# A change to a kernel

A Trainium2 kernel in Tile. Each change is traced through the code before it is run; then its result is given, and at the end why.

## The inputs

From the reference program:

~~~python
D_MODEL = 1024
BATCH = 1
SEQ = 1024
DEPTH = 1
DEC_BATCH = 8
DEC_SEQ = 1
PAST_LEN = 2048
PAGE_SIZE = 128
N_MEM = 256
SB_HEADS = 8
SB_HEAD_DIM = 64
SB_WIDTH = SB_HEADS * SB_HEAD_DIM
SB_BIAS_INIT = -6.0
CONV_WIDTH = D_MODEL // 2
CONV_K = 3
XA_HEADS = 4
XA_HEAD_DIM = D_MODEL // 8
XA_WIDTH = XA_HEADS * XA_HEAD_DIM
D_FF = 4 * D_MODEL
Q_BLOCK = 128
N_BRANCH = 3
RMS_EPS = 1e-6
IN_COLS = 3 * SB_WIDTH + 3 * CONV_WIDTH + XA_WIDTH
IN_SPLITS = tuple(np.cumsum([SB_WIDTH, SB_WIDTH, SB_WIDTH, CONV_WIDTH, CONV_WIDTH, CONV_WIDTH])[:].tolist())
kernel_name = 'stickbreak_shortconv_memxattn_hybrid_step'
_drawn_inputs = setup_inputs
def setup_inputs(seed: int = 0) -> dict:
    key = jax.random.key(seed)
    ks = jax.random.split(key, 32)
    n_pages = PAST_LEN // PAGE_SIZE
    n_phys = (DEC_BATCH * n_pages * 5) // 4
    nrm = lambda k, shp, s: jax.random.normal(k, shp, jnp.float32) * s
    gain = lambda k: 1.0 + nrm(k, (DEPTH, D_MODEL), 0.05)
    page_table = jax.random.permutation(ks[7], n_phys)[:DEC_BATCH * n_pages].reshape(DEC_BATCH, n_pages).astype(jnp.int32)
    return {
        'x_prompt': nrm(ks[0], (BATCH, SEQ, D_MODEL), 1.0),
        'x_sample': nrm(ks[1], (DEC_BATCH, DEC_SEQ, D_MODEL), 1.0),
        'mem_prompt': nrm(ks[2], (BATCH, N_MEM, D_MODEL), 1.0),
        'cache_k_pages': nrm(ks[3], (DEPTH, n_phys, PAGE_SIZE, SB_HEADS, SB_HEAD_DIM), 1.0),
        'cache_v_pages': nrm(ks[4], (DEPTH, n_phys, PAGE_SIZE, SB_HEADS, SB_HEAD_DIM), 1.0),
        'page_table': page_table,
        'cache_mem_k': nrm(ks[5], (DEPTH, DEC_BATCH, N_MEM, XA_HEADS, XA_HEAD_DIM), 1.0),
        'cache_mem_v': nrm(ks[6], (DEPTH, DEC_BATCH, N_MEM, XA_HEADS, XA_HEAD_DIM), 1.0),
        'state_conv': nrm(ks[8], (DEPTH, DEC_BATCH, CONV_K - 1, CONV_WIDTH), 1.0),
        'g_mix_pre': gain(ks[9]),
        'w_in': nrm(ks[10], (DEPTH, D_MODEL, IN_COLS), D_MODEL ** -0.5),
        'b_sb': SB_BIAS_INIT + nrm(ks[25], (DEPTH, SB_HEADS), 0.1),
        'w_conv': nrm(ks[11], (DEPTH, CONV_K, CONV_WIDTH), CONV_K ** -0.5),
        'g_mem': gain(ks[12]),
        'w_mem_kv': nrm(ks[13], (DEPTH, D_MODEL, 2 * XA_WIDTH), D_MODEL ** -0.5),
        'w_gate': nrm(ks[14], (DEPTH, D_MODEL, N_BRANCH * D_MODEL), D_MODEL ** -0.5),
        'b_gate': nrm(ks[15], (DEPTH, N_BRANCH * D_MODEL), 0.1),
        'w_sb_o': nrm(ks[16], (DEPTH, SB_WIDTH, D_MODEL), SB_WIDTH ** -0.5),
        'w_conv_o': nrm(ks[17], (DEPTH, CONV_WIDTH, D_MODEL), CONV_WIDTH ** -0.5),
        'w_xa_o': nrm(ks[18], (DEPTH, XA_WIDTH, D_MODEL), XA_WIDTH ** -0.5),
        'w_o': nrm(ks[19], (DEPTH, D_MODEL, D_MODEL), D_MODEL ** -0.5),
        'g_mix_post': gain(ks[20]),
        'g_ffn_pre': gain(ks[21]),
        'w_up': nrm(ks[22], (DEPTH, D_MODEL, D_FF), D_MODEL ** -0.5),
        'w_down': nrm(ks[23], (DEPTH, D_FF, D_MODEL), D_FF ** -0.5),
        'g_ffn_post': gain(ks[24]),
    }
def setup_inputs(seed=0):
    import zlib
    import numpy as np
    out = dict(_drawn_inputs(seed))
    spreads = {}
    factors = {'b_sb': 8.0}
    for name, (base, spread) in spreads.items():
        noise = np.random.default_rng([zlib.crc32(name.encode()), seed]).standard_normal(out[name].shape)
        drawn = base * np.exp(spread * noise) if base else spread * noise
        out[name] = __import__('jax').numpy.asarray(drawn.astype(out[name].dtype))
    for name, factor in factors.items():
        out[name] = (out[name] * factor).astype(out[name].dtype)
    return out
~~~

## The kernel

This version passes the check below. Parts that the changes do not touch are left out, as marked.

~~~python
import heapq
from contextlib import ExitStack
import concourse.bass as bass
import concourse.tile as tile
from concourse import mybir
from concourse.masks import make_identity
F32 = mybir.dt.float32
F32R = mybir.dt.float32r
BF16 = mybir.dt.bfloat16
I32 = mybir.dt.int32
AF = mybir.ActivationFunctionType
ALU = mybir.AluOpType
AX = mybir.AxisListType
PSUM = bass.MemoryType.PSUM
DRAM = bass.MemoryType.DRAM
P = 128
D = 1024
KT = D // P
S = 1024
NB = 8
NT = S + NB
CHUNKS = ((0, 384), (384, 384), (768, 264))
# ... lines 23 to 25 left out
NMEM = 256
NPG = 16
EPS = 1e-6
XSC = 128.0 ** -0.5
NEG = -2.0 ** 100
G_POST, G_PRE, G_FFN, B_GATE, W_CONV, G_MIX, G_MEM = 0, 8, 16, 24, 48, 60, 68
def body(ctx, tc, I, O):
# ... lines 33 to 40 left out
    cmv = I["cache_mem_v"][0].rearrange("b (t p) h d -> b p t (h d)", p=P)
# ... lines 42 to 57 left out
    def pool(stack, name, bufs=1, **kw):
        return stack.enter_context(tc.tile_pool(name=name, bufs=bufs, reuse_waits="tile", **kw))
    nc.scalar.preload_act_table_set("natural_log_exp_and_others")
    dram = ctx.enter_context(tc.tile_pool(name="dram", bufs=1, space=DRAM))
# ... lines 62 to 64 left out
    qscr = dram.tile([2, NB, 512], F32, name="qscr")
    dscr = dram.tile([2, NB, 512], F32, name="dscr")
# ... lines 67 to 70 left out
    mkscr = dram.tile([4, P, 2, NMEM], F32, name="mkscr")
    mvscr = dram.tile([4, P, 2, 2, P], F32, name="mvscr")
    const = ctx.enter_context(tc.tile_pool(name="const", bufs=1))
    act = ctx.enter_context(tc.tile_pool(name="act", bufs=1))
    wp = ctx.enter_context(tc.tile_pool(name="wp", bufs=2))
# ... lines 76 to 83 left out
    ones_r = const.tile([P, P], F32R, name="ones_r")
    nc.vector.memset(ones_r.bitcast(F32), 1.0)
# ... lines 86 to 92 left out
    ptab = const.tile([1, NB * NPG], I32, name="ptab")
    def tok_rows(p, s, t0, rows):
        return p[t0:t0 + rows] if t0 < S else s[t0 - S:t0 - S + rows]
    def split(hi, lo, src, scale=None):
        if scale is None:
            nc.scalar.copy(out=hi, in_=src)
            nc.vector.tensor_tensor(out=lo, in0=src, in1=hi.bitcast(F32), op=ALU.subtract)
        else:
            nc.scalar.mul(out=hi, in_=src, mul=scale)
            nc.vector.scalar_tensor_tensor(out=lo, in0=src, scalar=scale, in1=hi.bitcast(F32),
                                           op0=ALU.mult, op1=ALU.subtract)
    def weights(src, pl=None, tag="w"):
        pl = pl or wp
        kt, n = src.shape[1], src.shape[2]
        assert kt * n == 1024
        raw = pl.tile([P, kt, n], F32, name=tag + "r")
        hi = pl.tile([P, kt, n], F32R, name=tag + "h")
        lo = pl.tile([P, kt, n], F32R, name=tag + "l")
        nc.sync.dma_start(out=raw, in_=src)
        split(hi, lo, raw)
        return hi, lo
    def wview(w, c0, n, k0=0, k1=None):
        return w.rearrange("(k p) n -> p k n", p=P)[:, k0:k1, c0:c0 + n]
# ... lines 116 to 122 left out
    def newton(r, v, t):
        nc.vector.tensor_tensor(out=t, in0=r, in1=r, op=ALU.mult)
        nc.vector.tensor_tensor(out=t, in0=t, in1=v, op=ALU.mult)
        nc.vector.tensor_scalar(out=t, in0=t, scalar1=-0.5, scalar2=1.5, op0=ALU.mult, op1=ALU.add)
        nc.vector.tensor_tensor(out=r, in0=r, in1=t, op=ALU.mult)
    class Stream:
        def __init__(self):
            self.t, self.seq, self.events, self.units, self.done = 0.0, 0, [], [], {"f"}
            self.cur = None
        def at(self, dt, fn):
# ... lines 133 to 142 stand in the diff
                    d = next(gen)
                except StopIteration:
                    return
                if isinstance(d, str):
                    self.when(d, step)
                else:
                    self.at(d, step)
            self.at(dt, step)
        def add(self, name, wfn, body):
            self.units.append((name, wfn, body))
        def _unit(self):
            if self.cur is None:
                if not self.units:
                    return None
                name, wfn, body = self.units.pop(0)
                wv = self.pre if self.pre is not None else wfn()
# ... lines 159 to 165 stand in the diff
        def _fire(self):
            while self.events and self.events[0][0] <= self.t:
                heapq.heappop(self.events)[2]()
        def run(self, stop=None):
            while True:
# ... lines 171 to 181 left out
                except StopIteration:
                    self.done.add(u[0])
                    self.cur = None
        def until(self, name):
            self.run(lambda: name in self.done)
    S_ = Stream()
    def cost(n):
        return 3 * n / 2.4
    def gemm(pp, xh, xl, evac, tag="g", order=range(NC)):
        def body(wv, nxt):
            nxt()
            for c in order:
                c0, cn = CHUNKS[c]
                ps = pp.tile([P, 512], F32, name=tag)[:, :cn]
# ... lines 196 to 206 stand in the diff
    pg = pool(pab, "ps_g", 2, space=PSUM)
    pf = ExitStack()
    sp_ = pool(pf, "fill", 6)
# ... lines 210 to 212 left out
    dp = pool(patt, "dec", 1)
    kvp = pool(patt, "kv", 3)
    z = dp.tile([P, NPG, NB * 8], F32, name="z")
    w = dp.tile([P, NPG, NB * 8], F32, name="w")
    xs = dp.tile([P, 2, NB * 4], F32, name="xs")
    xw = dp.tile([P, 2, NB * 4], F32, name="xw")
    def small(shape, dt=F32, name="sm"):
        return sp_.tile(shape, dt, name=name, tag="sm")
# ... lines 221 to 223 left out
    def norm_rows(src, rows):
        xt = np_.tile([P, D], F32, name="xt", bufs=6)
        nc.sync.dma_start(out=xt[:rows], in_=src)
        junk = np_.tile([P, D], F32, name="junk", bufs=1)
        ss = np_.tile([P, 3], F32, name="ss", bufs=6)[:rows]
        v, r, t = ss[:, 0:1], ss[:, 1:2], ss[:, 2:3]
        nc.scalar.activation(out=junk[:rows], in_=xt[:rows], func=AF.Square, accum_out=v)
        nc.vector.tensor_scalar(out=v, in0=v, scalar1=1.0 / D, scalar2=EPS, op0=ALU.mult, op1=ALU.add)
        nc.scalar.activation(out=r, in_=v, func=AF.Ln)
        nc.scalar.activation(out=r, in_=r, func=AF.Exp, scale=-0.5)
        newton(r, v, t)
        nc.vector.tensor_scalar(out=xt[:rows], in0=xt[:rows], scalar1=r, scalar2=None, op0=ALU.mult)
        return xt
    def norm_col(tiles, gcol, dh, dl, k):
# ... lines 238 to 245 left out
        nc.scalar.activation(out=dh[:, k], in_=zt[:, :n], func=AF.Copy, scale=g)
        nc.vector.scalar_tensor_tensor(out=dl[:, k], in0=zt[:, :n], scalar=g, in1=dh[:, k].bitcast(F32),
                                       op0=ALU.mult, op1=ALU.subtract)
# ... lines 249 to 258 left out
    nc.gpsimd.dma_start(out=ptab, in_=I["page_table"].rearrange("b n -> (b n)").unsqueeze(0))
# ... lines 260 to 262 left out
    memh = np1.tile([P, KT, NMEM], F32R, name="memh")
    meml = np1.tile([P, KT, NMEM], F32R, name="meml")
    for k in range(KT):
        norm_col(mem_rows, G_MEM, memh, meml, k)
    def norm_x():
        for c in (2, 0, 1):
# ... lines 269 to 273 left out
            S_.done.add(f"x{c}")
# ... lines 275 to 278 left out
        pt = p1.tile([P, 4, P], F32, name="f")
# ... lines 280 to 282 left out
    def mem_k(h):
        def body(wv, nxt):
            nxt()
            ps = pg.tile([P, 512], F32, name="g")[:, :NMEM]
            for k in range(KT):
                mm3(ps, wv[0][:, k], wv[1][:, k], memh[:, k], meml[:, k], k == 0, k == KT - 1)
                yield cost(NMEM)
            kf = np_.tile([P, NMEM], F32, name="mkf")
            nc.scalar.copy(out=kf, in_=ps)
# ... lines 292 to 297 stand in the diff
                    nc.tensor.transpose(out=pt[:, t], in_=kf[:, t * P:t * P + P], identity=ident)
                ko = np_.tile([P, 2, P], F32, name="mko")
                nc.vector.tensor_copy(out=ko, in_=pt[:, :2])
                nc.sync.dma_start(out=mk_prompt[:, h * P:(h + 1) * P].rearrange("(t p) d -> p t d", p=P), in_=ko)
            S_.at(1800, lambda: S_.when("f", late))
        return body
    mvps = {}
    def mem_v(hp, k0):
        def body(wv, nxt):
# ... lines 307 to 309 left out
            for k in range(4):
                for t in range(2):
                    ts = slice(t * P, t * P + P)
                    mm3(mvps[hp][t], memh[:, k0 + k, ts], meml[:, k0 + k, ts], wv[0][:, k], wv[1][:, k],
# ... lines 314 to 317 left out
            for t in range(2):
                vo = np_.tile([P, 256], F32, name="mvo")
                nc.scalar.copy(out=vo, in_=mvps[hp][t])
                nc.sync.dma_start(out=mv_prompt[t * P:t * P + P, hp * 256:hp * 256 + 256], in_=vo)
                mv = np_.tile([P, 2, 256], F32R, name="mv")
                split(mv[:, 0], mv[:, 1], vo)
                for i in range(2):
                    nc.sync.dma_start(out=mvscr[2 * hp:2 * hp + 2, :, i, t].rearrange("h p c -> p h c"),
# ... lines 326 to 331 stand in the diff
        nc.vector.tensor_copy(out=r, in_=pt[:NB, 0])
        nc.sync.dma_start(out=dst, in_=r)
    def qproj(pr):
        def ev(c, cs, ps):
            ts = slice(cs.start, min(cs.stop, S))
            n = ts.stop - ts.start
            qh, ql = small([P, 384], F32R, "qh")[:, :n], small([P, 384], F32R, "ql")[:, :n]
            split(qh, ql, ps[:, :n], 0.125)
            for i, t in enumerate((qh, ql)):
                nc.sync.dma_start(out=qhl[2 * pr:2 * pr + 2, i, :, ts], in_=t.bitcast(F32))
            if cs.stop > S:
                qd = small([P, NB], name="qd")
                nc.scalar.mul(out=qd, in_=ps[:, n:], mul=0.125)
                S_.at(2500, lambda: S_.when("f", lambda: rows_out(qd, qscr[0, :, P * pr:P * pr + P])))
        return gemm(pg, xh, xl, ev, order=(2, 0, 1))
    def kproj(pr):
        def ev(c, cs, ps):
            ts = slice(cs.start, min(cs.stop, S))
            n = ts.stop - ts.start
            kf = small([P, 384], name="kf")[:, :cs.stop - cs.start]
            nc.scalar.copy(out=kf, in_=ps)
            kh, kl = small([P, 384], F32R, "kh")[:, :n], small([P, 384], F32R, "kl")[:, :n]
# ... lines 354 to 359 stand in the diff
                for i, (o, rows) in enumerate(TILES[c]):
                    nc.tensor.transpose(out=pt[:rows, i], in_=kf[:, o:o + rows], identity=ident)
                m = n // P
                nc.vector.tensor_copy(out=ko[:, :m], in_=pt[:, :m])
                kc = slice(P * pr, P * pr + P)
                nc.sync.dma_start(out=k_prompt[ts, kc].rearrange("(t p) d -> p t d", p=P), in_=ko[:, :m])
                if m < len(TILES[c]):
                    nc.vector.tensor_copy(out=ko[:NB, m], in_=pt[:NB, m])
                    nc.sync.dma_start(out=k_sample[:, kc], in_=ko[:NB, m])
            S_.at(2500, lambda: S_.when("f", late))
        return gemm(pg, xh, xl, ev, order=(2, 0, 1))
    def vproj(half):
        cs = slice(half * 256, half * 256 + 256)
        def body(wv, nxt):
            wv, wb = wv
            nxt()
            ps = {}
            def acc(t, k0):
                c, o = t // 3, (t % 3) * P
                rows = P if t < 8 else NB
                wt = wb if k0 else wv
# ... lines 381 to 384 left out
            def ev(t):
                rows = P if t < 8 else NB
                vf = small([P, 256], name="vf")
                nc.scalar.copy(out=vf[:rows], in_=ps[t][:rows])
                nc.sync.dma_start(out=tok_rows(v_prompt, v_sample, t * P, rows)[:, cs], in_=vf[:rows])
                if t < 8:
                    vt = small([P, 384], F32R, name="vt").bitcast(F32)
                    vt = wk.tile([P, 2, 4, 64], F32R, name="vt", tag="th")
                    split(vt[:, :, 0:4:3], vt[:, :, 1:3], vf.rearrange("p (a e d) -> p a e d", e=2, d=64))
                    nc.sync.dma_start(out=vscr[4 * half:4 * half + 4, :, t].rearrange("h p c -> p h c"),
                                      in_=vt.bitcast(F32).rearrange("p a f d -> p (a f d)").rearrange("p (h c) -> p h c", h=4))
            for t in range(0, 8, 2):
                for i in (t, t + 1):
                    ps[i] = pg.tile([P, 512], F32, name="g")[:, :256]
                    yield from acc(i, 0)
                if t == 6:
                    ps[8] = p1.tile([P, 512], F32, name="f")[:, :256]
                    S_.done.discard("f")
                    yield from acc(8, 0)
                for i in (t, t + 1):
                    yield from acc(i, 4)
                    ev(i)
            yield from acc(8, 4)
            ev(8)
            S_.done.add("f")
        return body
    def gates(t):
        def ev(c, cs, ps):
            lg = small([P, 384], name="lg")[:, :cs.stop - cs.start]
            nc.scalar.activation(out=lg, in_=ps, func=AF.Identity, bias=vecs[:, B_GATE + t:B_GATE + t + 1])
            nc.sync.dma_start(out=lgscr[t][:, cs], in_=lg)
        return gemm(pg, xh, xl, ev)
    def xproj(h):
        def ev(c, cs, ps):
            ts = slice(cs.start, min(cs.stop, S))
            n = ts.stop - ts.start
            qh, ql = small([P, 384], F32R, "qh")[:, :n], small([P, 384], F32R, "ql")[:, :n]
            split(qh, ql, ps[:, :n])
            for i, t in enumerate((qh, ql)):
                nc.sync.dma_start(out=xqs[h, :, i, ts], in_=t.bitcast(F32))
            if cs.stop > S:
                qd = small([P, NB], name="qd")
                nc.scalar.copy(out=qd, in_=ps[:, n:])
                S_.at(2500, lambda: S_.when("f", lambda: rows_out(qd, qscr[1, :, P * h:P * h + P])))
        return gemm(pg, xh, xl, ev)
    def add_gemm(name, src, body):
        S_.add(name, lambda: weights(src), body)
    conv_t = {}
    def conv(f, part):
        def ev(c, cs, ps):
            if part == 0:
                if c == 0:
                    conv_t["cx"] = cp.tile([P, 2 + NT], F32, name="cx", bufs=1)
                    conv_t["cv"] = cp.tile([P, NT], F32, name="cv", bufs=1)
                    nc.gpsimd.memset(conv_t["cx"][:, 0:2], 0.0)
                nc.scalar.copy(out=conv_t["cx"][:, 2 + cs.start:2 + cs.stop], in_=ps)
                return
            cx, cv = conv_t["cx"], conv_t["cv"]
            if part == 1:
                o = cx[:, 2 + cs.start:2 + cs.stop]
                nc.vector.tensor_tensor(out=o, in0=ps, in1=o, op=ALU.mult)
# ... lines 446 to 448 left out
            nc.vector.tensor_tensor(out=cv[:, cs], in0=ps, in1=cv[:, cs], op=ALU.mult)
            if c == NC - 1:
                nc.sync.dma_start(out=yscr[4 + f], in_=cv)
        def taps(cx, cv):
            wc = [vecs[:, W_CONV + 4 * i + f:W_CONV + 4 * i + f + 1] for i in range(3)]
            o = cv[:, :S]
            nc.scalar.activation(out=o, in_=cx[:, 0:S], func=AF.Copy, scale=wc[0])
            for i in (1, 2):
                nc.vector.scalar_tensor_tensor(out=o, in0=cx[:, i:i + S], scalar=wc[i], in1=o,
                                               op0=ALU.mult, op1=ALU.add)
            o = cv[:, S:NT]
            sv = stT[:, f].rearrange("p (b i) -> p b i", i=2)
            nc.vector.tensor_scalar(out=o, in0=sv[:, :, 0], scalar1=wc[0], scalar2=None, op0=ALU.mult)
# ... lines 462 to 467 stand in the diff
                cn = small([10, P], name="cn")
                nc.vector.tensor_copy(out=cn, in_=pt[:10, 0])
                fs = slice(f * P, (f + 1) * P)
                nc.sync.dma_start(out=conv_prompt[:, fs], in_=cn[0:2])
                nc.sync.dma_start(out=conv_sample[:, 1, fs], in_=cn[2:10])
            S_.at(3000, lambda: S_.when("f", late))
        return gemm(pg, xh, xl, ev)
    def zblock(h, q, hk, hl, qi):
        L = P * (qi + 1)
        cuts = (0, L) if L <= 512 else (0, L // 2, L)
        bias = bsb[:, h:h + 1]
        a = wk.tile([P, 1024], F32, name="a")[:, :L]
        m = wk.tile([P, 1024], F32, name="m", bufs=4)[:, :L]
        d = wk.tile([P, 1024], F32, name="d", bufs=1)[:, :L]
        zs = []
        for k0, k1 in zip(cuts[:-1], cuts[1:]):
# ... lines 484 to 487 left out
            nc.tensor.matmul(out=zt[:, :kn - k0], lhsT=q, rhs=hl[:, k0:kn], start=False, stop=not diag)
# ... lines 489 to 493 left out
            nc.scalar.activation(out=a[:, k0:k1], in_=zz, func=AF.Abs, bias=bias)
            nc.scalar.activation(out=m[:, k0:k1], in_=zz, func=AF.Relu, bias=bias)
            zs.append((zz, k0, k1))
        nc.scalar.activation(out=a, in_=a, func=AF.Exp, scale=-1.0)
        nc.vector.tensor_scalar(out=d, in0=a, scalar1=1.0, scalar2=1.0, op0=ALU.add, op1=ALU.subtract)
        nc.gpsimd.tensor_tensor(out=d, in0=a, in1=d, op=ALU.subtract)
        nc.scalar.activation(out=a, in_=a, func=AF.Ln, bias=1.0)
# ... lines 501 to 503 left out
        for zz, k0, k1 in zs:
            nc.vector.scalar_tensor_tensor(out=m[:, k0:k1], in0=zz, scalar=bias, in1=m[:, k0:k1],
                                           op0=ALU.add, op1=ALU.subtract)
        nc.scalar.activation(out=m, in_=m, func=AF.Exp)
        return m
    ATT_NS = 74000.0
    LSUM = [(4 * qp + 3) * P for qp in range(4)]
    def attention():
        heads, hqs, ws = {}, {}, {}
        def load_k(h):
            hk = hd.tile([P, S], F32R, name="hk", bufs=1)
            hl = hd.tile([P, S], F32R, name="hl", bufs=1)
            for i, t in enumerate((hk, hl)):
                for j in range(2):
                    nc.sync.dma_start(out=t[64 * j:64 * j + 64].bitcast(F32), in_=khl[i, h])
            heads[h] = [hk, hl, None]
        def load_v(h):
            hv = hd.tile([P, 8, P], F32R, name="hv")
            nc.sync.dma_start(out=hv.bitcast(F32), in_=vscr[h])
            heads[h][2] = hv
        def load_q(p):
            h, qp = divmod(p, 4)
            hq = hd.tile([P, 256], F32R, name="hq", bufs=3)
            nc.sync.dma_start(out=hq.bitcast(F32), in_=qhl[h].rearrange("i d t -> (i d) t")[:, qp * 256:(qp + 1) * 256])
            hqs[p] = hq
        def qk(p, b):
            h, qp = divmod(p, 4)
            hk, hl, _ = heads[h]
            ws[p, b] = zblock(h, hqs[p][:, b * P:(b + 1) * P], hk, hl, 2 * qp + b)
# ... lines 533 to 536 left out
        def tr(p, r, av):
# ... lines 538 to 542 left out
            for j in range(2):
                for b in range(2):
                    if j0 + j <= 2 * qp + b:
                        nc.tensor.transpose(out=pt[:, j, b * P:(b + 1) * P],
                                            in_=ws[p, b][:, (j0 + j) * P:(j0 + j + 1) * P], identity=ident)
# ... lines 548 to 554 stand in the diff
            e = h % 2
            own = slice(64 * e, 64 * e + 64)
            oth = slice(64 - 64 * e, 128 - 64 * e)
            hv = heads[h][2]
            if r == 0:
                av[0] = p1.tile([P, 512], F32, name="av")[:, :256]
            th, tl = av[1 + r]
            for j in range(2):
                nc.tensor.matmul(out=av[0], lhsT=hv[:, 2 * r + j], rhs=th[:, j], start=(r + j == 0), stop=False)
                nc.tensor.matmul(out=av[0], lhsT=hv[:, 2 * r + j], rhs=tl[:, j], start=False, stop=(r == qp and j == 1))
                S_.t += 218
            if r == qp:
                tmp = wk.tile([P, 256], F32, name="yt2")
                nc.scalar.copy(out=tmp[own], in_=av[0][oth])
                nc.vector.tensor_tensor(out=tmp[own], in0=av[0][own], in1=tmp[own], op=ALU.add)
# ... lines 570 to 581 left out
        for p in range(32):
# ... lines 583 to 588 left out
            R = qp + 1
            nxt = LSUM[(qp + 1) % 4] / sum(LSUM)
            W = ATT_NS * (0.6 * nxt + 0.4 * R / 10)
            evs = []
            if p < 31:
                evs += [(0.0, qk, (p + 1, 0)), (0.42 * W, qk, (p + 1, 1))]
            else:
                W *= 0.5
# ... lines 597 to 603 stand in the diff
                yield max(0.0, t0 + t - S_.t)
                fn(*args)
            yield max(0.0, t0 + W - S_.t)
        S_.done.add("att")
    def xattn():
        for h in range(4):
            yield f"x{h}p"
            yield 5000
            mk = cp.tile([P, 2, NMEM], F32R, name="mk", bufs=1)
            mv = cp.tile([P, 2, 2, P], F32R, name="mv", bufs=1)
# ... lines 614 to 620 stand in the diff
                sc = p1.tile([P, 2, 256], F32, name="f")
                for j in range(2):
                    qs = slice(j * P, (j + 1) * P)
# ... lines 624 to 636 stand in the diff
                yield "f"
                pt = p1.tile([P, 2, 256], F32, name="f")
                for t in range(2):
                    for j in range(2):
                        nc.tensor.transpose(out=pt[:, t, j * P:(j + 1) * P], in_=pr[:, j, t * P:(t + 1) * P],
                                            identity=ident)
# ... lines 643 to 649 stand in the diff
                for t in range(2):
# ... lines 651 to 657 stand in the diff
    z4 = z.rearrange("p g (b h) -> p g b h", h=8)
    w4 = w.rearrange("p g (b h) -> p g b h", h=8)
# ... lines 660 to 666 stand in the diff
        t = kv_tile().rearrange("p (g c) -> p g c", g=2)
        with ExitStack() as order:
            if gathers:
                order.enter_context(tc.issue_after(gathers[-1].ins))
            for j in range(2):
                i = b * NPG + u * 2 + j
                v = nc.values_load(ptab[0:1, i:i + 1], engines=[nc.sync.engine], min_val=0, max_val=n_phys - 1)
                last = nc.sync.dma_start(out=t[:, j], in_=cache[bass.ds(v, 1)].rearrange("o p d -> (o p) d"))
# ... lines 675 to 683 stand in the diff
        nc.tensor.matmul(out=ps, lhsT=ones_r[:, 0:1], rhs=hi[:, 512:], start=False, stop=True)
        S_.t += 430
        row = dp.tile([P, 512], F32, name="row", tag="qb")[:1]
        nc.scalar.copy(out=row, in_=ps)
        nc.sync.dma_start(out=dscr[i, b:b + 1], in_=row)
    def dec_out(i, kt0):
        yd = kv_tile("yd")[:NB, :512]
        nc.sync.dma_start(out=yd, in_=dscr[i])
        yield 8000
        yield "f"
        pt = p1.tile([P, 4, P], F32, name="f")
        for f in range(4):
            nc.tensor.transpose(out=pt[:, f, :NB], in_=yd[:, f * P:(f + 1) * P], identity=ident[:NB, :NB])
            S_.t += 60
        yt = dp.tile([P, 4, NB], F32, name="yt")
        nc.vector.tensor_copy(out=yt, in_=pt[:, :, :NB])
        nc.sync.dma_start(out=yscr[kt0:kt0 + 4, :, S:NT].rearrange("k p t -> p k t"), in_=yt)
    def decode():
        yield "q3"
        yield 8000
        for b in range(NB):
            with low():
                qb = dp.tile([P, 512], F32, name="qb")
                nc.sync.dma_start(out=qb, in_=qscr[0, b].partition_broadcast(P))
            for u in range(8):
                with low():
                    t = pages(k_pages, b, u)
                    eng = nc.gpsimd if u % 4 == 3 else nc.vector
                    eng.tensor_tensor(out=t, in0=t, in1=qb.unsqueeze(1).to_broadcast([P, 2, 512]), op=ALU.mult)
                    nc.vector.tensor_reduce(out=z4[:, 2 * u:2 * u + 2, b, :],
                                            in_=t.rearrange("p g (h d) -> p g h d", d=64), axis=AX.X, op=ALU.add)
                yield KN_NS
        yield "x3p"
        for b in range(NB):
            with low():
                t = kv_tile().rearrange("p (t c) -> p t c", t=2)
                nc.sync.dma_start(out=t, in_=cmk[b])
                qb = dp.tile([P, 512], F32, name="qb")
                nc.sync.dma_start(out=qb, in_=qscr[1, b].partition_broadcast(P))
                nc.vector.tensor_tensor(out=t, in0=t, in1=qb.unsqueeze(1).to_broadcast([P, 2, 512]), op=ALU.mult)
                nc.vector.tensor_reduce(out=xs4[:, :, b, :], in_=t.rearrange("p t (h d) -> p t h d", d=P),
                                        axis=AX.X, op=ALU.add)
            yield KN_NS
        yield 4000
        zf = z.rearrange("p g (b h) -> p (g b) h", h=8)
        nc.vector.tensor_tensor(out=zf, in0=zf, in1=bsb.unsqueeze(1).to_broadcast([P, NPG * NB, 8]), op=ALU.add)
        zz = z.rearrange("p g c -> p (g c)")
        wf = w.rearrange("p g c -> p (g c)")
        for i in (1, 0):
            zh, m = zz[:, i * 512:(i + 1) * 512], wf[:, i * 512:(i + 1) * 512]
            a = dp.tile([P, 512], F32, name="da", bufs=2)
            d = dp.tile([P, 512], F32, name="dd")
            nc.scalar.activation(out=a, in_=zh, func=AF.Abs)
            nc.scalar.activation(out=a, in_=a, func=AF.Exp, scale=-1.0)
            nc.vector.tensor_scalar(out=m, in0=zh, scalar1=0.0, scalar2=None, op0=ALU.max)
            nc.vector.tensor_scalar(out=d, in0=a, scalar1=1.0, scalar2=1.0, op0=ALU.add, op1=ALU.subtract)
            nc.vector.tensor_tensor(out=d, in0=a, in1=d, op=ALU.subtract)
            nc.vector.tensor_tensor(out=m, in0=m, in1=d, op=ALU.add)
            nc.scalar.activation(out=a, in_=a, func=AF.Ln, bias=1.0)
# ... lines 743 to 745 left out
        for g0 in (12, 8, 4, 0):
# ... lines 747 to 751 left out
            st = dp.tile([P, 512], F32, name="st", tag="da", bufs=2)[:64]
            pr = pt[:64].rearrange("p g t -> p (g t)")
            nc.vector.tensor_tensor_scan(out=st[:, ::-1], data0=pr[:, ::-1], data1=zero[:64].to_broadcast([64, 512]),
# ... lines 755 to 762 left out
            gs = slice(g0, g0 + 4)
            nc.vector.tensor_tensor(out=w[:, gs], in0=z[:, gs], in1=pt[:, :4], op=ALU.subtract)
            nc.scalar.activation(out=w[:, gs], in_=w[:, gs], func=AF.Exp)
            yield 4000
        yield "f"
        pt = p1.tile([P, 4, P], F32, name="f")
# ... lines 769 to 771 left out
        mx = dp.tile([32, 2], F32, name="dmx")
        sm = mx[:, 1:2]
# ... lines 774 to 780 stand in the diff
        yield 8000
        yield "f"
        pt = p1.tile([P, 4, P], F32, name="f")
        for t in range(2):
            nc.tensor.transpose(out=pt[:, t, :32], in_=pr[:, t * P:(t + 1) * P], identity=ident[:32, :32])
        nc.vector.tensor_copy(out=xw, in_=pt[:, :2, :32])
        for b in range(NB):
            with low():
                t = kv_tile().rearrange("p (t c) -> p t c", t=2)
                nc.sync.dma_start(out=t, in_=cmv[b])
                tv = t.rearrange("p t (h d) -> p t h d", d=P)
                wv = xw4[:, :, b, :].unsqueeze(3).to_broadcast([P, 2, 4, P])
                nc.vector.tensor_tensor(out=tv, in0=tv, in1=wv, op=ALU.mult)
                nc.gpsimd.tensor_tensor(out=t[:, 0], in0=t[:, 0], in1=t[:, 1], op=ALU.add)
# ... lines 795 to 801 stand in the diff
                    wv = w4[:, 2 * u:2 * u + 2, b, :].unsqueeze(3).to_broadcast([P, 2, 8, 64])
                    tv = t.rearrange("p g (h d) -> p g h d", d=64)
                    nc.vector.tensor_tensor(out=tv, in0=tv, in1=wv, op=ALU.mult)
                    if u == 0:
                        nc.gpsimd.tensor_tensor(out=acc, in0=t[:, 0], in1=t[:, 1], op=ALU.add)
                    else:
                        nc.gpsimd.tensor_tensor(out=t[:, 0], in0=t[:, 0], in1=t[:, 1], op=ALU.add)
                        nc.gpsimd.tensor_tensor(out=acc, in0=acc, in1=t[:, 0], op=ALU.add)
                yield VN_NS
            S_.spawn(dec_sum(0, b, acc))
            if b == 1:
                S_.spawn(dec_out(1, 8))
        yield 16000
        yield from dec_out(0, 0)
        S_.done.add("dec")
    for h in range(4):
        add_gemm(f"mk{h}", wview(w_mkv, h * P, P), mem_k(h))
    for hp in range(2):
        for k0 in (0, 4):
            add_gemm(f"mv{hp}{k0}", wview(w_mkv, 512 + hp * 256, 256, k0, k0 + 4), mem_v(hp, k0))
    S_.spawn(norm_x())
# ... lines 823 to 826 left out
    cp = pool(patt, "pb_br", 2)
# ... lines 828 to 840 left out
    for f in range(4):
        for i, c0 in enumerate((2048, 2560, 1536)):
            add_gemm(f"c{f}{i}", wview(w_in, c0 + f * P, P), conv(f, i))
    for t in range(24):
        add_gemm(f"gate{t}", wview(w_gate, t * P, P), gates(t))
    S_.spawn(attention())
    S_.spawn(xattn())
    S_.spawn(decode())
# ... lines 849 to 852 left out
    def chunk_rstd(pl, pp, acc):
        n = acc.shape[1]
        sh = pl.tile([P, 384], F32R, name="sh", bufs=1)[:, :n]
        sl = pl.tile([P, 384], F32R, name="sl", bufs=1)[:, :n]
        split(sh, sl, acc)
        yield 2500
        ps = pp.tile([P, 512], F32, name="st", bufs=1)[:, :n]
        nc.tensor.matmul(out=ps, lhsT=ones_r, rhs=sh, start=True, stop=False)
        nc.tensor.matmul(out=ps, lhsT=ones_r, rhs=sl, start=False, stop=True)
# ... lines 862 to 865 left out
        nc.scalar.activation(out=r, in_=ps, func=AF.Ln, scale=1.0 / D, bias=eps)
        nc.vector.tensor_scalar(out=v, in0=ps, scalar1=1.0 / D, scalar2=EPS, op0=ALU.mult, op1=ALU.add)
        nc.scalar.activation(out=r, in_=r, func=AF.Exp, scale=-0.5)
        newton(r, v, t)
        return r
    def add_square(pl, acc, src, first, eng):
        if first:
            nc.scalar.activation(out=acc, in_=src, func=AF.Square)
        else:
            sq = pl.tile([P, 384], F32, name="sq")[:, :acc.shape[1]]
            nc.scalar.activation(out=sq, in_=src, func=AF.Square)
            eng.tensor_tensor(out=acc, in0=acc, in1=sq, op=ALU.add)
    mh, ml = act_tiles()
    with ExitStack() as pc:
# ... lines 880 to 885 left out
        def load_lg(bi, n):
            br = (1, 2, 0)[bi]
            lg = ck.tile([P, NT], F32, name="lg", bufs=3)
# ... lines 889 to 892 left out
        def load_ys(bi):
            br = (1, 2, 0)[bi]
            yss[bi] = []
            for k in range(4):
# ... lines 897 to 900 left out
                split(yh, yl, yr)
                yss[bi].append((yh, yl))
        def merge(bi, n2):
            def body(wv, nxt):
# ... lines 905 to 908 left out
                wh, wl = wv
                ys = yss[bi]
                for n in (n2, n2 + 1):
# ... lines 912 to 917 left out
                    ns = slice((n % 2) * P, (n % 2) * P + P)
                    pss = [pm.tile([P, 512], F32, name="m")[:, :cn] for _, cn in CHUNKS]
                    idx = [(c, k) for k in range(4) for c in range(NC)] if n == 0 else \
                        [(c, k) for c in range(NC) for k in range(4)]
                    for c, k in idx:
                        c0, cn = CHUNKS[c]
                        cs = slice(c0, c0 + cn)
                        ps = pss[c]
                        mm3(ps, wh[:, k, ns], wl[:, k, ns], ys[k][0][:, cs], ys[k][1][:, cs], k == 0, k == 3)
                        yield cost(cn)
                        if k < 3:
                            continue
                        if bi == 0:
                            nc.vector.tensor_tensor(out=macc[:, n, cs], in0=ps, in1=lg[:, cs], op=ALU.mult)
# ... lines 932 to 942 left out
    hh, hl = act_tiles()
# ... lines 944 to 949 left out
    wop = tc.tile_pool(name="pd_wo", bufs=KT, reuse_waits="tile", side="right")
    wop = pwo.enter_context(wop)
    wo = {}
    def load_wo(n):
        raw = wp.tile([P, KT, P], F32, name="wr")
        hi = wop.tile([P, KT, P], F32R, name="woh")
        lo = wop.tile([P, KT, P], F32R, name="wol")
# ... lines 957 to 959 left out
    def oproj(c, n):
        c0, cn = CHUNKS[c]
        def body(wv, nxt):
            if n == 0:
                mos[c] = (ck.tile([P, KT, 384], F32, name="mo")[:, :, :cn],
                          ck.tile([P, 384], F32, name="acc")[:, :cn])
# ... lines 966 to 970 left out
            mo, acc = mos[c]
# ... lines 972 to 982 left out
    def post(c):
        c0, cn = CHUNKS[c]
        mo, acc = mos[c]
# ... lines 986 to 992 left out
        acc = ck.tile([P, 384], F32, name="acc")[:, :cn]
# ... lines 994 to 1018 left out
    fr = tc.tile_pool(name="pe_r", bufs=1, reuse_waits="tile", side="right")
# ... lines 1020 to 1051 left out
    def wdown(f, pl=None):
        src = w_down[f * P:(f + 1) * P].unsqueeze(1)
# ... lines 1054 to 1056 left out
    def down(f0, wds, n, c):
        c0, cn = CHUNKS[c]
        cs = slice(c0, c0 + cn)
        ns = slice(n * P, n * P + P)
        ps = pw.tile([P, 512], F32, name="w")[:, :cn]
        for k, (wh, wl) in enumerate(wds):
# ... lines 1063 to 1080 left out
    def finish(c):
        c0, cn = CHUNKS[c]
# ... lines 1083 to 1092 left out
        for i, (o, rows) in enumerate(TILES[c]):
            yo = ys[:, i * D:(i + 1) * D] if (i + 1) * D <= KT * cn else wdp.tile([P, D], F32, name="dr")
# ... lines 1095 to 1132 left out
def kernel(**inputs):
# ... lines 1134 to 1137 left out
    arrays, I, O = {}, {}, []
    for name in _INS:
        a = np.ascontiguousarray(inputs[name])
        arrays[f"in_{name}"] = a
        I[name] = nc.dram_tensor(f"in_{name}", a.shape, mybir.dt.from_np(a.dtype), kind="ExternalInput").ap()
# ... lines 1143 to 1149 left out
~~~

## The check

Each version is built for the chip and then run in the instruction-level simulator with its race detector on. The run must end, and the outputs must be finite and agree with the reference within bounds. A version can fail by a data race, a semaphore race, a deadlock, NaN or inf, wrong values, a read of memory that it has not written, or a refusal by the build. The simulator fills memory that was never written with NaN and refuses most reads of bytes that still belong to an earlier tile. Tile gives a tile its slot at its first write; tiles of one tag take their slots in the order in which the code first writes them, while other ready work may be reordered; a deadlock over slots is found when the kernel is built. The race detector takes semaphore waits and drains, with what follows from them, as order. Queue order serves between TensorE's matmuls and transposes, except in the row-tile case below; on another engine it does not order a compute instruction's write after an earlier compute instruction's read, whatever the distance. It also counts as data races, when nothing orders them, two engines on one PSUM bank and 32-partition quadrant, reads included; two matmuls from different row tiles of one tiling mode into one bank and quadrant; and two Pool instructions in which different Q7 cores both read or both write the same 16 partitions, the cores being counted from each operand's start partition. A wait on an engine's compute instruction covers its earlier compute instructions. Most reads of SBUF or PSUM bytes last written under another tensor's name are refused, padding included.

## Change 1, to the kernel above

~~~diff
--- before.py
+++ after.py
@@ -133,10 +133,12 @@
             heapq.heappush(self.events, (self.t + dt, self.seq, fn))
             self.seq += 1
         def when(self, name, fn):
-            if name in self.done:
+            if name in self.done and (name != "f" or self.t >= self.f_next):
+                if name == "f":
+                    self.f_next = self.t + 4000
                 fn()
             else:
-                self.at(1000, lambda: self.when(name, fn))
+                self.at(500, lambda: self.when(name, fn))
         def spawn(self, gen, dt=0.0):
             def step():
                 try:
@@ -159,7 +161,7 @@
                 self.pre = None
                 self.cur = (name, body(wv, self._next))
             return self.cur
-        pre = None
+        pre, f_next = None, 0.0
         def _next(self):
             if self.units and self.pre is None and self.units[0][1] is not None:
                 self.pre = self.units[0][1]()
@@ -196,11 +198,19 @@
                 for k in range(KT):
                     mm3(ps, wv[0][:, k], wv[1][:, k], xh[c][:, k], xl[c][:, k], k == 0, k == KT - 1)
                     yield cost(cn)
-                evac(c, slice(c0, c0 + cn), ps)
+                with high():
+                    evac(c, slice(c0, c0 + cn), ps)
         return body
-    LOW = 40000
+    LOW, HIGH = 40000, 4000
     def low():
         return tc.high_priority(offset=-LOW)
+    def high():
+        return tc.high_priority(offset=HIGH)
+    def highp(fn):
+        def g():
+            with high():
+                fn()
+        return g
     pe_order = ctx.enter_context(tc.manual_schedule(engines={nc.tensor.engine}))
     xh, xl = act_tiles()
     pab = ExitStack()
@@ -292,6 +302,7 @@
             mk = np_.tile([P, 2, NMEM], F32R, name="mk")
             split(mk[:, 0], mk[:, 1], kf)
             nc.sync.dma_start(out=mkscr[h], in_=mk.bitcast(F32))
+            @highp
             def late():
                 pt = p1.tile([P, 4, P], F32, name="f")
                 for t in range(2):
@@ -326,6 +337,9 @@
                                       in_=mv[:, i].bitcast(F32).rearrange("p (h c) -> p h c", h=2))
         return body
     def rows_out(src, dst):
+        with high():
+            rows_out_(src, dst)
+    def rows_out_(src, dst):
         pt = p1.tile([P, 4, P], F32, name="f")
         nc.tensor.transpose(out=pt[:NB, 0], in_=src, identity=ident)
         r = small([NB, P], name="ro")
@@ -354,6 +368,7 @@
             split(kh, kl, kf[:, :n])
             for i, t in enumerate((kh, kl)):
                 nc.sync.dma_start(out=khl[i, 2 * pr:2 * pr + 2, :, ts], in_=t.bitcast(F32))
+            @highp
             def late():
                 pt = p1.tile([P, 4, P], F32, name="f")
                 ko = small([P, 3, P], name="ko")
@@ -462,6 +477,7 @@
             nc.vector.scalar_tensor_tensor(out=o, in0=sv[:, :, 1], scalar=wc[1], in1=o, op0=ALU.mult, op1=ALU.add)
             nc.vector.scalar_tensor_tensor(out=o, in0=cx[:, 2 + S:2 + NT], scalar=wc[2], in1=o,
                                            op0=ALU.mult, op1=ALU.add)
+            @highp
             def late():
                 pt = p1.tile([P, 4, P], F32, name="f")
                 nc.tensor.transpose(out=pt[:10, 0], in_=cx[:, S:2 + NT], identity=ident)
@@ -548,7 +564,8 @@
                         S_.t += 109
             th = wk.tile([P, 2, 256], F32R, name="th")
             tl = wk.tile([P, 2, 256], F32R, name="tl")
-            split(th, tl, pt)
+            with high():
+                split(th, tl, pt)
             av.append((th, tl))
         def pv(p, r, av):
             h, qp = divmod(p, 4)
@@ -597,7 +614,7 @@
             av = [None]
             for r in range(R):
                 t0 = (r + 0.1) / R * W
-                evs += [(t0, tr, (p, r, av)), (t0 + max(1800.0, min(3500.0, 0.6 * W / R)), pv, (p, r, av))]
+                evs += [(t0, tr, (p, r, av)), (t0 + max(2200.0, min(5500.0, 0.75 * W / R)), pv, (p, r, av))]
             evs.sort(key=lambda e: e[0])
             t0 = S_.t
             for t, fn, args in evs:
@@ -614,7 +631,7 @@
             nc.sync.dma_start(out=mk.bitcast(F32), in_=mkscr[h])
             nc.sync.dma_start(out=mv.bitcast(F32), in_=mvscr[h])
             for q0 in range(0, S, 256):
-                xq = cp.tile([P, 2, 256], F32R, name="xq")
+                xq = cp.tile([P, 2, 256], F32R, name="xq", bufs=1)
                 nc.sync.dma_start(out=xq.bitcast(F32), in_=xqs[h][:, :, q0:q0 + 256])
                 yield XA_NS
                 yield "f"
@@ -624,13 +641,14 @@
                     mm3(sc[:, j], xq[:, 0, qs], xq[:, 1, qs], mk[:, 0], mk[:, 1], True, True)
                     S_.t += cost(256)
                 mx = cp.tile([P, 2], F32, name="mx")
-                nc.vector.tensor_reduce(out=mx, in_=sc, axis=AX.X, op=ALU.max)
-                nc.vector.tensor_scalar(out=mx, in0=mx, scalar1=-XSC, scalar2=None, op0=ALU.mult)
                 sm = cp.tile([P, 2], F32, name="sm")
                 pr = cp.tile([P, 2, 256], F32, name="pr", bufs=1)
-                for j in range(2):
-                    nc.scalar.activation(out=pr[:, j], in_=sc[:, j], func=AF.Exp, scale=XSC, bias=mx[:, j:j + 1],
-                                         accum_out=sm[:, j:j + 1])
+                with high():
+                    nc.vector.tensor_reduce(out=mx, in_=sc, axis=AX.X, op=ALU.max)
+                    nc.vector.tensor_scalar(out=mx, in0=mx, scalar1=-XSC, scalar2=None, op0=ALU.mult)
+                    for j in range(2):
+                        nc.scalar.activation(out=pr[:, j], in_=sc[:, j], func=AF.Exp, scale=XSC, bias=mx[:, j:j + 1],
+                                             accum_out=sm[:, j:j + 1])
                 nc.vector.reciprocal(out=sm, in_=sm)
                 nc.vector.tensor_tensor(out=pr, in0=pr, in1=sm.unsqueeze(2).to_broadcast([P, 2, 256]), op=ALU.mult)
                 yield XA_NS
@@ -643,7 +661,8 @@
                         S_.t += 109
                 th = wk.tile([P, 2, 256], F32R, name="xth", tag="th")
                 tl = wk.tile([P, 2, 256], F32R, name="xtl", tag="tl")
-                split(th, tl, pt)
+                with high():
+                    split(th, tl, pt)
                 yield XA_NS
                 yield "f"
                 av = p1.tile([P, 512], F32, name="f")[:, :256]
@@ -651,7 +670,8 @@
                     mm3(av, mv[:, 0, t], mv[:, 1, t], th[:, t], tl[:, t], t == 0, t == 1)
                     S_.t += cost(256)
                 yo = cp.tile([P, 256], F32, name="yo", bufs=1)
-                nc.scalar.copy(out=yo, in_=av)
+                with high():
+                    nc.scalar.copy(out=yo, in_=av)
                 nc.sync.dma_start(out=yscr[8 + h][:, q0:q0 + 256], in_=yo)
         S_.done.add("xa")
     XA_NS = 7500.0
@@ -660,7 +680,7 @@
     xs4 = xs.rearrange("p t (b h) -> p t b h", h=4)
     xw4 = xw.rearrange("p t (b h) -> p t b h", h=4)
     gathers = []
-    KN_NS, VN_NS = 3700.0, 3000.0
+    KN_NS, VN_NS, DS_NS = 3700.0, 3200.0, 20000.0
     def kv_tile(name="kv"):
         return kvp.tile([P, 1024], F32, name=name, tag="kv")
     def pages(cache, b, u):
@@ -675,9 +695,11 @@
         gathers.append(last)
         return t
     def dec_sum(i, b, acc):
+        yield DS_NS
         hi = kvp.tile([P, 1024], F32R, name="hl", tag="kv")
-        split(hi[:, :512], hi[:, 512:], acc)
-        yield 9000
+        with high():
+            split(hi[:, :512], hi[:, 512:], acc)
+        yield 4000
         yield "f"
         ps = p1.tile([P, 512], F32, name="f")[:1]
         nc.tensor.matmul(out=ps, lhsT=ones_r[:, 0:1], rhs=hi[:, :512], start=True, stop=False)
@@ -774,7 +796,7 @@
         mx = mx[:, 0:1]
         nc.vector.tensor_reduce(out=mx, in_=sv, axis=AX.X, op=ALU.max)
         nc.vector.tensor_scalar(out=mx, in0=mx, scalar1=-XSC, scalar2=None, op0=ALU.mult)
-        pr = dp.tile([P, 512], F32, name="va")[:32, :NMEM]
+        pr = dp.tile([P, 512], F32, name="va", bufs=2)[:32, :NMEM]
         nc.scalar.activation(out=pr, in_=sv, func=AF.Exp, scale=XSC, bias=mx, accum_out=sm)
         nc.vector.reciprocal(out=sm, in_=sm)
         nc.vector.tensor_scalar(out=pr, in0=pr, scalar1=sm, scalar2=None, op0=ALU.mult)
@@ -795,7 +817,7 @@
             S_.spawn(dec_sum(1, b, t[:, 0]), 3000)
             yield VN_NS
         for b in range(NB):
-            acc = dp.tile([P, 512], F32, name="va")
+            acc = dp.tile([P, 512], F32, name="va", bufs=2)
             for u in range(8):
                 with low():
                     t = pages(v_pages, b, u)
~~~

### Trace

1. Hunks in order.
 - `when`: "f" is now granted at most once per 4000 ns of `S_.t`, and the poll goes from 1000 to 500 ns. `f_next` becomes a class attribute.
 - `gemm`, and `high`/`highp`: priority +4000 around evacuations. No buffer changes.
 - `mem_k`, `kproj`, `taps`: `late` is wrapped. `rows_out` is wrapped in `high()`.
 - `tr`: its `split` is wrapped in `high()`.
 - `attention`: the `pv` offset goes from max(1800, min(3500, 0.6W/R)) to max(2200, min(5500, 0.75W/R)). This concerns tags `th`, `tl`.
 - `xattn`: `xq` goes to bufs=1, and there are three `high()` wraps.
 - Constants: VN_NS goes from 3000 to 3200, and DS_NS = 20000 is new.
 - `dec_sum`: `yield DS_NS` now precedes the `hl` tile (tag `kv`), and the later yield goes from 9000 to 4000.
 - `va` goes to bufs=2 in both places.

2. `when`. Can a waiter be lost? With "f" in `done` and `self.t < f_next`, the else branch reposts at +500, and `self.t` grows with the events. `f_next` starts as a class attribute at 0.0 and becomes an instance attribute at the first grant. `self.f_next = self.t + 4000` is set before `fn()`, so a nested request inside `fn` sees the new limit. No waiter is dropped. Direct `p1.tile(... name="f")` uses in `vproj` do not go through `when`, and their guard `S_.done.discard("f")` still blocks others.

3. `highp`. `@highp` turns `late` into `g`, which takes no arguments, and `S_.when("f", late)` calls it with none. `fn` is bound per call of `highp`, so each `late` keeps its own closure. `rows_out_` is defined after `rows_out` but before any call. `high` is defined inside `body` before the first stream run, and the evacuations run later. Names resolve.

4. Priority and data order. Does raising priority remove a dependency? Tile derives RAW, WAR and WAW from tile accesses, and priority only orders ready work. The tensor engine is under `manual_schedule`, so its order is the code order. In the `xattn` softmax, `mx`, `sm` and `pr` are now all named before the reduce. They are still first written in the order mx, pr and sm, each under its own tag. No new race.

5. `pv` timing. LSUM = 384, 896, 1408, 1920; the sum is 4608. For qp=3, W = 74000*(0.6*0.0833+0.4*0.4) = 15540 and W/R = 3885. The offset is max(2200, 2914) = 2914, so `pv` r comes before `tr` r+1 at +3885. For qp=0, W is about 11600 and the offset is 5500, inside W. For p=31, W/R is about 1942 and the offset is 2200, so `tr` r+1 now precedes `pv` r. Then `pv` r at +2200 precedes `tr` r+2 at +3885, so two `th` tiles are live together. The bufs of `wk` are in left-out lines, so this stays open and nothing rests on it.

6. `xq` bufs=1. The next `xq` DMA waits until the score matmuls of the previous one have read it. The order `mm3(sc...)` of trip q0, then the DMA of trip q0+256, is code order, so nothing circular arises. Space: `xq` gives back 2 KiB per partition in `cp`, and `va` takes 2 KiB in `dp`. These nearly cancel in total.

7. `va` bufs=2. One b of the V loop takes 8*3200 = 25600 ns. `acc` of b is handed to `dec_sum(0, b, acc)` after its last trip, and the split follows about 20000 ns later. `acc` of b+1 is written at once into the second slot. `acc` of b+2 is first written about 25600 after the spawn, which is later than 20000. So the split of b is issued before the slot of b is wanted again. For the page values this holding is sound, since `acc` is not a `kv` tile.

8. The other caller of `dec_sum` is the `cmv` loop:
 `t = kv_tile().rearrange("p (t c) -> p t c", t=2)` … `S_.spawn(dec_sum(1, b, t[:, 0]), 3000)` then `yield VN_NS`.
 Here the `acc` argument is a slice of a `kv` tile, and `kvp = pool(patt, "kv", 3)` has three slots for tag "kv". Question: how long does t_b stay live now?

9. Before the change, the spawn event was pushed at +3000 ahead of the loop's own +3000 event, so it had the lower `seq` and ran first. The code order was t_0, hl_0, t_1, hl_1, and so on. Each t_b was read by its split before the next t was written.

10. After the change, take time 0 at the first trip.
 - t=0: `nc.sync.dma_start(out=t, in_=cmv[0])` first-writes t_0.
 - t=3000: `dec_sum` for b=0 starts and meets `yield DS_NS`. Its next step is at 23000.
 - t=3200: t_1. t=6400: t_2. t=9600: t_3. The middle and last trips are t_4 at 12800 and t_7 at 22400.
 - t=23000: hl_0 is created, and `split(hi[:, :512], hi[:, 512:], acc)` reads t_0.
 `S_.t` may overshoot a little, but events are popped in time order, and 9600 against 23000 leaves no doubt. The order of first writes in tag "kv" is thus t_0, t_1, t_2, t_3, …, hl_0.

11. Slots. t_0, t_1 and t_2 hold all three. The DMA into t_3 is the fourth first write and needs one of them released. The release of a tile depends on all its accessors. The last reader of t_0 is `nc.scalar.copy(out=hi, in_=src)` with its subtract, in `dec_sum(1, 0, …)`. That copy writes hl_0, itself a `kv` tile, whose first write cannot come before t_3's. The same holds for t_1, whose reader writes hl_1, and for t_2. Earlier `kv` tiles (pages and `cmk`) have their readers in the code before this point, so they give back their slots but add none beyond three.

12. Could reordering save it? `high()` around the split raises its priority and `low()` lowers the DMA's. But tiles of one tag are first written in code order, so hl_0 cannot overtake t_3. Even with no such order, hl_0 would need a fourth slot while t_0, t_1 and t_2 are still unread. The cycle is t_3 waits for t_0's release, which waits for hl_0's write, which waits for t_3's.

13. Remaining place: `dec_out(1, 8)` is spawned at b == 1 of the V loop, with a read of `dscr[1]` after 8 `dec_sum` stores. t_7's `dec_sum` splits at about 22400+23000 = 45400, and its store follows roughly 4000 later plus the "f" wait. The V loop begins near 25600, and b=1 ends near 25600+51200 = 76800. Even with the "f" gate, this store is normally written before the `dscr` read, so that read is not the first failure.

14. Weighing: steps 10 to 12 give a circular slot wait on tag "kv" on every schedule. It follows from the unconditional `yield DS_NS` meeting the `kv`-backed `acc`. The open point in step 5 would at worst be the same kind of failure. Forecast: the builder is expected to find the deadlock over the `kv` slots before any simulation.

Verdict before the run: it deadlocks (chance of passing: 4 in 100).

### Result

The version deadlocked.

~~~text
DeadlockException: Deadlock detected!
Tile kv_8818 (needed by I-8819, InstDMACopy from kernel.py::812) is waiting for a slot of tag 'kv' (without tag= or offset=, a tile's tag is its name) of pool 'kv' (bufs=3); all of that tag's slots are held by kv_8704, kv_8749, kv_8789.
Tile hv_10671 (needed by I-10672, InstDMACopy from kernel.py::538) is waiting for a slot of tag 'hv' (without tag= or offset=, a tile's tag is its name) of pool 'pb_hd' (bufs=2); all of that tag's slots are held by hv_8114, hv_9142.
Tile hk_10054 (needed by I-10056, InstDMACopy from kernel.py::534) is waiting for a slot of tag 'hk' (without tag= or offset=, a tile's tag is its name) of pool 'pb_hd' (bufs=1); all of that tag's slots are held by hk_8692.
Tile hl_10055 (needed by I-10058, InstDMACopy from kernel.py::534) is waiting for a slot of tag 'hl' (without tag= or offset=, a tile's tag is its name) of pool 'pb_hd' (bufs=1); all of that tag's slots are held by hl_8693.
Tile xq_10081 (needed by I-10082, InstDMACopy from kernel.py::635) is waiting for a slot of tag 'xq' (without tag= or offset=, a tile's tag is its name) of pool 'pb_br' (bufs=1); all of that tag's slots are held by xq_9212.
Tile wh_9122 (needed by I-9125, InstTensorCopy from kernel.py::98) is waiting for a slot of tag 'wh' (without tag= or offset=, a tile's tag is its name) of pool 'wp' (bufs=2); all of that tag's slots are held by wh_8733, wh_8905.
Tile wr_9714 (needed by I-9717, InstDMACopy from kernel.py::111) is waiting for a slot of tag 'wr' (without tag= or offset=, a tile's tag is its name) of pool 'wp' (bufs=2); all of that tag's slots are held by wr_9121, wr_9450.
Tile hq_9596 (needed by I-9597, InstDMACopy from kernel.py::543) is waiting for a slot of tag 'hq' (without tag= or offset=, a tile's tag is its name) of pool 'pb_hd' (bufs=3); all of that tag's slots are held by hq_8698, hq_9002, hq_9282.
If the tiles on a line above must be live at the same time, raise bufs= for their tag or give some of them another tag.
[cut]
~~~

## Trying a fix

Steps 10 to 12 found it: kv_8818 at line 812 is t_3; kv_8704, kv_8749 and kv_8789 are t_0 to t_2. The `cmv` sums need short holds, awaited in turn. `DS_NS` also makes `dec_out(0, 0)` read `dscr[0]` before row 7's store, so completion marks replace `yield 16000`.

~~~diff
--- before.py
+++ after.py
@@ -696,5 +696,6 @@
         return t
     def dec_sum(i, b, acc):
-        yield DS_NS
+        if i == 0:
+            yield DS_NS
         hi = kvp.tile([P, 1024], F32R, name="hl", tag="kv")
         with high():
@@ -709,4 +710,5 @@
         nc.scalar.copy(out=row, in_=ps)
         nc.sync.dma_start(out=dscr[i, b:b + 1], in_=row)
+        S_.done.add(f"ds{i}{b}")
     def dec_out(i, kt0):
         yd = kv_tile("yd")[:NB, :512]
@@ -815,6 +817,6 @@
                 nc.vector.tensor_tensor(out=tv, in0=tv, in1=wv, op=ALU.mult)
                 nc.gpsimd.tensor_tensor(out=t[:, 0], in0=t[:, 0], in1=t[:, 1], op=ALU.add)
-            S_.spawn(dec_sum(1, b, t[:, 0]), 3000)
             yield VN_NS
+            yield from dec_sum(1, b, t[:, 0])
         for b in range(NB):
             acc = dp.tile([P, 512], F32, name="va", bufs=2)
@@ -834,5 +836,6 @@
             if b == 1:
                 S_.spawn(dec_out(1, 8))
-        yield 16000
+        for b in range(NB):
+            yield f"ds0{b}"
         yield from dec_out(0, 0)
         S_.done.add("dec")
~~~

Each `cmv` trip now writes t, splits it into hl and issues the matmuls before the next t, so two `kv` slots suffice whatever the wait for "f". The V loop keeps its 20000 delay and both `va` slots; `dec_out(0, 0)` follows all eight stores. The decode branch gets longer on the `S_.t` timeline, which moves later work against left-out code. The overlap of two `th` tiles at p=31 stays a risk, since the bufs of `wk` are not printed. A pass is likely. Chance of passing: 77 in 100.

The patched version passed the check.

The run confirms that the `kv` cycle is gone and that the whole passes the check; it was not run on a chip. The patch cures the deadlock. It gives up `DS_NS` for the `cmv` sums and their overlap between trips, more order than likely needed, since `b`+1 now also waits for "f" and the matmuls. The `ds0` marks close a read that no run reached alone. No other place to mend shows.

## Why change 1 failed

The deciding rule comes from the check's text: tiles of one tag are first written in the order in which the code writes them. A tile's last reader must therefore not first write a tile of that tag behind a full set of waiting ones.

Before the change, the spawn at 3000 and `yield VN_NS` at 3000 tied and the spawn came first, so each split stood before the next `t`. The `hl` tiles were freed by matmuls that need no later "kv" slot.

On a chip. The build stops while the instructions are being ordered, so no program exists and nothing reaches a chip.

The trace in hindsight. The forecast was right. Step 10 decided it, by setting t_3 at 9600 against hl_0 at 23000, and step 11 closed the cycle. In step 12 the sentence that begins "Even with no such order" holds only once t_0, t_1 and t_2 have all taken their slots, so it does not show that the cycle would stand without the order. The split into hl_0 needs only t_0, so without that order hl_0 could take the third slot ahead of t_2; the code order alone forces the cycle. Step 5 left a doubt over the left-out bufs of `wk`; the patched version keeps those offsets and passed, so they brought no deadlock there. Step 13 looked at the `dscr[1]` read and missed the one of `dscr[0]`: after the last spawn `dec_out(0, 0)` starts at 16000, while row 7 is stored at 24000 or later. The deadlock stopped the build before that could show.

To carry over. When a delay is put in front of the last reader of a rotating tile, count how many tiles of that tag the producer loop writes within the delay against bufs, and check whether the reader itself first writes a tile of the same tag. Then compare the delay with every fixed wait that a later reader of the result relies on.
